# A change to a kernel

A Trainium2 kernel in raw Bass for eight cores. Each change is traced through the code before it is run; then its result is given, and at the end why.

## The inputs

From the reference program:

~~~python
D_MODEL = 2048
BATCH = 32
SEQ = 256
DEPTH = 1
DEC_BATCH = 8
DEC_SEQ = 1024
PAST_LEN = 256
GRID_W = 64
HEAD_DIM = 128
N_HEADS_TOTAL = D_MODEL // HEAD_DIM
N_HEADS_A = N_HEADS_TOTAL // 2
N_HEADS_B = N_HEADS_TOTAL - N_HEADS_A
N_KV_B = max(1, N_HEADS_B // 4)
MIX_WIDTH = N_HEADS_TOTAL * HEAD_DIM
WIN_H = 8
WIN_W = 16
D_FF = 5632
ROPE_THETA = 10000.0
EPS = 1e-6
Q_BLOCK = 128
NEG_INF = -1e30
A_WIDTH = N_HEADS_A * HEAD_DIM
B_Q_WIDTH = N_HEADS_B * HEAD_DIM
B_KV_WIDTH = N_KV_B * HEAD_DIM
IN_COLS = 3 * A_WIDTH + B_Q_WIDTH + 2 * B_KV_WIDTH
kernel_name = "hybrid_natten_gqa_dit_step"
def setup_inputs(seed: int = 0) -> dict:
    key = jax.random.key(seed)
    ks = jax.random.split(key, 24)
    f32 = jnp.float32
    nrm = lambda k, s, sc: jax.random.normal(k, s, f32) * sc
    return {
        "x_prompt": nrm(ks[0], (BATCH, SEQ, D_MODEL), 1.0),
        "x_sample": nrm(ks[1], (DEC_BATCH, DEC_SEQ, D_MODEL), 1.0),
        "c": nrm(ks[2], (DEC_BATCH, D_MODEL), 1.0),
        "cache_a_k": nrm(ks[3], (DEC_BATCH, DEPTH, N_HEADS_A, PAST_LEN, HEAD_DIM), 1.0),
        "cache_a_v": nrm(ks[4], (DEC_BATCH, DEPTH, N_HEADS_A, PAST_LEN, HEAD_DIM), 1.0),
        "cache_b_k": nrm(ks[5], (DEC_BATCH, DEPTH, N_KV_B, PAST_LEN, HEAD_DIM), 1.0),
        "cache_b_v": nrm(ks[6], (DEC_BATCH, DEPTH, N_KV_B, PAST_LEN, HEAD_DIM), 1.0),
        "c_ctx": nrm(ks[7], (D_MODEL,), 1.0),
        "w_mod": nrm(ks[8], (DEPTH, D_MODEL, 6 * D_MODEL), D_MODEL ** -0.5),
        "b_mod": nrm(ks[9], (DEPTH, 6 * D_MODEL), 0.01),
        "g_attn_pre": 1.0 + nrm(ks[10], (DEPTH, D_MODEL), 0.01),
        "g_attn_post": 1.0 + nrm(ks[11], (DEPTH, D_MODEL), 0.01),
        "g_ffn_pre": 1.0 + nrm(ks[12], (DEPTH, D_MODEL), 0.01),
        "g_ffn_post": 1.0 + nrm(ks[13], (DEPTH, D_MODEL), 0.01),
        "w_in": nrm(ks[14], (DEPTH, D_MODEL, IN_COLS), D_MODEL ** -0.5),
        "rpb": nrm(ks[15], (DEPTH, N_HEADS_A, 2 * WIN_H - 1, 2 * WIN_W - 1), 0.1),
        "g_qnorm": 1.0 + nrm(ks[16], (DEPTH, HEAD_DIM), 0.01),
        "g_knorm": 1.0 + nrm(ks[17], (DEPTH, HEAD_DIM), 0.01),
        "w_out": nrm(ks[18], (DEPTH, MIX_WIDTH, D_MODEL), MIX_WIDTH ** -0.5),
        "w_up": nrm(ks[19], (DEPTH, D_MODEL, 2 * D_FF), D_MODEL ** -0.5),
        "conv_w": nrm(ks[20], (DEPTH, 3, 2 * D_FF), 3 ** -0.5),
        "conv_b": nrm(ks[21], (DEPTH, 2 * D_FF), 0.01),
        "w_down": nrm(ks[22], (DEPTH, D_FF, D_MODEL), D_FF ** -0.5),
    }
~~~

## The kernel

This version passes the check below. Parts that the changes do not touch are left out, as marked.

~~~python
import numpy as np
from contextlib import ExitStack
import concourse.bass as bass
import concourse.mybir as mybir
from concourse.bass_utils import run_bass_kernel_spmd
F32 = mybir.dt.float32
BF16 = mybir.dt.bfloat16
AF = mybir.ActivationFunctionType
ALU = mybir.AluOpType
AX = mybir.AxisListType
D = 2048
T = 1024
NT = 8
DFF = 5632
EPS = 1e-6
SCALE = 128 ** -0.5
NEG = -30000.0
# ... lines 18 to 24 stand in the diff
        self.eng = eng
        self.fn = fn
        self.deps = []
        self.signal = False
        self.sem = None
        self.val = 0
        self.dma = dma
class Sched:
# ... lines 33 to 35 left out
        self.banks = {}
# ... lines 37 to 79 left out
    def add(self, eng, fn, outs, ins, rk=(), wk=(), dma_sem=None):
        op = Op(eng, fn, dma_sem is not None)
# ... lines 82 to 88 left out
        if op.dma:
            p = self.dma_prev.get(dma_sem)
# ... lines 91 to 93 left out
            c = self.dma_cnt.get(dma_sem, 0) + 16
            self.dma_cnt[dma_sem] = c
            op.sem = dma_sem
            op.val = c
        rd, wr = set(rk), set(wk)
        for lst, dst in ((ins, rd), (outs, wr)):
# ... lines 100 to 112 left out
        ch = ("d", dma_sem) if op.dma else eng
# ... lines 114 to 136 left out
    def emit_block(self, block, sems, dma_sems):
        for eng in COMPUTE:
            c = 0
            for op in self.streams[eng]:
                if not op.dma:
# ... lines 142 to 144 left out
                    op.sem = eng
        S = self
        def run(eng, e):
            known = {}
            for op in S.streams[eng]:
                need = {}
                for d in op.deps:
                    key = ("d", d.sem) if d.dma else ("c", d.sem)
# ... lines 153 to 159 left out
                if op.dma:
                    ins.then_inc(dma_sems[op.sem], 16)
# ... lines 162 to 181 left out
H_AT, OT_AT, W_AT = 0, 32, (64, 80, 96)
B_AT, A_AT = 112, 144
WX_AT, E_AT = 112, 128
S_AT = 172
def build_program(stop_after=None):
    nc = bass.Bass("TRN2", target_bir_lowering=False)
    def din(name, shape):
        DRAM.add(name)
        return nc.dram_tensor(name, list(shape), F32, kind="ExternalInput")
    def dout(name, shape):
        DRAM.add(name)
        return nc.dram_tensor(name, list(shape), F32, kind="ExternalOutput")
# ... lines 194 to 197 left out
    cbk = din("cbk", (2, 256, 128)).ap()
    cbv = din("cbv", (2, 256, 128)).ap()
    w_mod = din("w_mod", (D, 6 * D)).ap()
# ... lines 201 to 207 stand in the diff
    w_up = din("w_up", (D, 2 * DFF)).ap()
    conv_w = din("conv_w", (3, 2 * DFF)).ap()
# ... lines 210 to 212 left out
    ropeR_d = din("ropeR", (128, 2, 8, 32)).ap()
    ropeK_d = din("ropeK", (128, 2, 32)).ap()
    mask_d = din("maskrev", (64, 64)).ap()
    yg = [dout("yp", (T, D)).ap(), dout("ys", (T, D)).ap()]
# ... lines 217 to 222 left out
    S = Sched()
    dsem_keys = []
    def op(eng, method, **kw):
        outs = [kw[k] for k in OUT_KEYS if isinstance(kw.get(k), bass.AP)]
        ins = [kw[k] for k in IN_KEYS if isinstance(kw.get(k), bass.AP)]
        return S.add(eng, lambda e, m=method, kw=kw: CALL[m](e, kw), outs, ins)
    def dma(eng, out, in_, sem, rk=(), wk=()):
# ... lines 230 to 235 stand in the diff
            return es.enter_context(nc.sbuf_tensor(name, list(shape), dt))
        M = sb("M", (128, 200 * 512), BF16)
        identf = sb("identf", (128, 128), F32)
# ... lines 239 to 251 stand in the diff
        PSB = PS[:, :].bitcast(BF16)
        def mb(at, n):
            o = int(at * 512)
            return M[:, o:o + n]
        def mf(at, n):
            o = int(at * 512)
            return M[:, o:o + 2 * n].bitcast(F32)
        ropeR = mf(138, 512).rearrange("p (z t d) -> p z t d", z=2, t=8)
        def bank(b, n=512):
            return PS[:, b * 512:b * 512 + n]
        def bankb(b, n=1024):
            return PSB[:, b * 1024:b * 1024 + n]
# ... lines 264 to 270 stand in the diff
        def mm(out, lhsT, rhs, start, stop, **kw):
# ... lines 272 to 279 left out
        def wadd(name, parts, shape, at, need=()):
            at_of[name] = len(plan)
            plan.append((name, parts, shape, at, need))
# ... lines 283 to 297 left out
        def mark(t):
            tokens.add(t)
            w_pump()
        def w_get(name):
            i = at_of[name]
            assert i < state["issued"], ("not loaded yet", name)
            a, b = plan[i][2]
            return mb(plan[i][3], a * b).rearrange("p (a b) -> p a b", a=a)
# ... lines 306 to 308 left out
        w_mod3 = w_mod.rearrange("(c p) n -> p c n", p=128)
        w_in3 = w_in.rearrange("(c p) n -> p c n", p=128)
        w_out3 = w_out.rearrange("(c p) n -> p c n", p=128)
# ... lines 312 to 314 left out
        IN_COL = {"qA0": 0, "qA1": 512, "kA0": 1024, "kA1": 1536, "vA0": 2048, "vA1": 2560, "qB0": 3072, "qB1": 3584, "kvB": 4096}
        rot = [0]
# ... lines 317 to 357 stand in the diff
        dma("sp", stg0[0:16, :, :], cond.ap().rearrange("r (c p) -> c r p", p=128), "c1")
        for i, (g_d, g_t) in enumerate(((g_qn, gq_bc), (g_kn, gk_bc))):
# ... lines 360 to 366 left out
        condT = mf(192, 32)
        op("dve", "tensor_copy", out=condT, in_=PS[:, 0:32])
# ... lines 369 to 375 stand in the diff
        GSEL = {1: 0, 2: 1, 4: 2, 5: 3}
        mod_home = {}
        def mod_begin(v, at, sem):
            mod_home[v] = (mf(at, 512), mf(at + 2, 512))
            mv, gg = mod_home[v]
# ... lines 381 to 387 stand in the diff
            for cc in range(4):
                for j in range(4):
                    mm(PS[32 * j:32 * j + 32, b * 512:(b + 1) * 512], scT[:, 4 * cq + cc, :], W[:, cc, j * 512:(j + 1) * 512],
                       cc == 0, cc == 3, tile_position=(0, 32 * j))
            w_done(nm)
            op("dve", "tensor_tensor", out=mv, in0=bank(b), in1=mv, op=ALU.add)
            if cq == 3:
                if v in (1, 4):
                    op("dve", "scalar_tensor_tensor", out=mv, in0=mv, scalar=1.0, in1=gg, op0=ALU.add, op1=ALU.mult)
                elif v in (2, 5):
                    op("dve", "tensor_tensor", out=mv, in0=mv, in1=gg, op=ALU.mult)
                if v in (2, 5):
                    vi = 0 if v == 2 else 1
                    for j in range(4):
# ... lines 402 to 412 stand in the diff
            return G
        hT = mb(H_AT, 16384).rearrange("p (c t) -> p c t", c=16)
# ... lines 415 to 420 left out
        def put_raw(t, xn, b0, b1):
# ... lines 422 to 424 left out
            for hf, bb in ((0, b0), (1, b1)):
# ... lines 426 to 429 left out
                else:
                    op("dve", "tensor_copy", out=dst, in_=src)
        def modulate(g, vi, t0, t1):
# ... lines 433 to 444 stand in the diff
                    rs = rstd(ss, 1, 1.0 / D)
                    op("dve", "tensor_scalar", out=xn, in0=xt, scalar1=rs, scalar2=None, op0=ALU.mult)
                if pend is not None:
# ... lines 448 to 469 stand in the diff
        class Side:
            def __init__(self, gen, total):
                self.gen = gen
                self.total = total
                self.t = 0.0
                self.live = True
            def step(self):
                try:
                    self.t += next(self.gen)
                except StopIteration:
                    self.live = False
                return self.live
            def finish(self):
                while self.step():
                    pass
        def corun(main, main_total, side, share=1.0):
            t = 0.0
            t0 = side.t
            want = (side.total - side.t) * share / main_total
            for c in main:
                t += c
                while side.live and side.t - t0 < t * want:
                    if not side.step():
                        break
        def run_all(gen):
            for _ in gen:
                pass
# ... lines 497 to 499 left out
        def views_B():
            return (mb(B_AT, 8192).rearrange("p (h t) -> p h t", h=8), mb(B_AT + 16, 2560).rearrange("p (h t) -> p h t", h=2),
# ... lines 502 to 513 stand in the diff
            else:
                qv, kv, vv = views_B()
            if nm[:2] == "qA" or (nm[:2] == "kA" and g == 1):
                for hh in range(4):
                    for tb in range(2):
                        b = nbank()
# ... lines 520 to 525 stand in the diff
                                op("dve", "tensor_scalar", out=qv[:, hh, tb * 512:(tb + 1) * 512].rearrange("p (r q) -> p r q", q=64),
                                   in0=bank(b).rearrange("p (r q) -> p r q", q=64)[:, :, ::-1], scalar1=SCALE, scalar2=None, op0=ALU.mult)
                            else:
                                op("dve", "tensor_scalar", out=qv[:, hh, tb * 512:(tb + 1) * 512], in0=bank(b), scalar1=SCALE,
                                   scalar2=None, op0=ALU.mult)
# ... lines 531 to 536 stand in the diff
                    icnt[0] += 1
                    ic = icnt[0]
# ... lines 539 to 569 stand in the diff
                if g == 0:
                    op("act", "copy", out=stg, in_=bank(b))
# ... lines 572 to 576 left out
            else:
# ... lines 578 to 600 left out
                if g == 1:
# ... lines 602 to 609 left out
                    for bb in range(2):
                        op("dve", "tensor_tensor", out=o5[:, :, :, bb, :], in0=s5[:, :, :, bb, :], in1=q5[:, :, :, bb, :],
# ... lines 612 to 627 stand in the diff
            pend.append(go)
        def cache_A(half, at, b):
            qv, kv, vv = views_A()
            for ch in range(2):
                dma("pool", vv[:, ch, :, :], cav[4 * half:4 * half + 4, ch * 128:(ch + 1) * 128, :].rearrange("h s d -> s h d"), "cv%d" % ch)
                st = mb(at + ch, 512).rearrange("p (h d) -> p h d", h=4)
                dma("pool", st, cak[4 * half:4 * half + 4, ch * 128:(ch + 1) * 128, :].rearrange("h s d -> s h d"), "ck%d" % ch)
            def go():
                for ch in range(2):
                    st = mb(at + ch, 512)
                    for h in range(4):
# ... lines 639 to 665 stand in the diff
            op("dve", "memset", ap=TM[0:64, :, 8:10, :], constant=NEG)
            op("dve", "memset", ap=TM[64:128, :, 0:1, :], constant=NEG)
            op("dve", "memset", ap=TM[64:128, :, 9:10, :], constant=NEG)
        def attn_A1(heads, half, ready):
# ... lines 670 to 770 left out
        def attn_B(g, sbanks, ozb, ready):
# ... lines 772 to 782 left out
            for i in range(ns + LAG):
                if i < ns:
# ... lines 785 to 787 left out
                    n = u["n"]
# ... lines 789 to 795 stand in the diff
                    u = units[ui]
# ... lines 797 to 804 left out
                    if cs[-1] == last:
                        r = rz[ui % 2][:, 0:n]
                        if g == 0:
                            op("act", "activation", out=r, in_=bank(zb)[:, 0:n], func=AF.Ln)
                            op("act", "activation", out=r, in_=r, func=AF.Exp, scale=-1.0)
                        else:
# ... lines 811 to 881 stand in the diff
            ready = lambda h, qdone=qdone: qdone[0] > h
            sA = Side((attn_A1 if g else attn_A0)(range(4), 1, ready), 52.0 if g else 12.0)
            t = 0.0
            for c in q1():
# ... lines 886 to 888 left out
                while sA.live and sA.t < lim - 1.5 and k < 3:
# ... lines 890 to 898 stand in the diff
            x_t = [mf(160 + 8 * i, 2048) for i in range(2)]
            xn_t = [mb(176 + 4 * i, 2048) for i in range(2)]
            junk = mb(192, 512)
# ... lines 902 to 905 left out
            def out_mm(t, j):
                W = w_get("out%d_%d" % (g, j))
# ... lines 908 to 927 left out
            for t in range(6):
                for j in range(4):
                    out_mm(t, j)
# ... lines 931 to 938 stand in the diff
                for t in (6, 7):
# ... lines 940 to 972 left out
            for qd in range(4):
                for (c0, ncz) in EG:
                    nm = "up%d_%d_%d" % (g, qd, c0)
                    W = w_get(nm)
# ... lines 977 to 998 left out
                    w_done(nm)
# ... lines 1000 to 1014 stand in the diff
                    return order[(dn[0] - 1) % len(order)]
                def down_mm(t, W, b, ks):
                    for k in ks:
                        mm(bank(b), gT[:, k, t * 128:(t + 1) * 128], W[:, k, :], k == 0, k == 10)
                def down_ev(t, j, b, ss=None):
                    f = f_t[t][:, j * 512:(j + 1) * 512]
                    if qd == 0:
                        op("act", "copy", out=f, in_=bank(b))
# ... lines 1023 to 1030 stand in the diff
                        bs = {}
                        pre = min(len(order), NT) if j == 0 else 0
# ... lines 1033 to 1035 left out
                        for t in range(NT):
                            if t < pre:
                                down_mm(t, W, bs[t], (10,))
# ... lines 1039 to 1075 stand in the diff
            S.emit_block(block, sems, dsems)
    return nc
# ... lines 1078 to 1092 left out
    half = 64
# ... lines 1094 to 1101 left out
    cs = np.clip(col - 8, 0, 48)
    valid = (col[None, :] >= cs[:, None]) & (col[None, :] < cs[:, None] + 16)
    mask = np.where(valid, 0.0, NEG).astype(np.float32)[::-1].copy()
    return R, K, mask, np.eye(128, dtype=np.float32)
def _rows(v):
    out = np.zeros((128, 512), np.float32)
# ... lines 1108 to 1113 stand in the diff
           conv_w, conv_b, w_down, _stop_after=None):
    f = lambda a: np.ascontiguousarray(np.asarray(a, dtype=np.float32))
# ... lines 1116 to 1121 left out
    bm = f(b_mod)[0]
    shared = {
# ... lines 1124 to 1130 stand in the diff
    in_maps = []
    for i in range(8):
# ... lines 1133 to 1147 left out
        outs.append(np.concatenate([R[i][n] for i in range(8)], axis=0)[:, None])
    return tuple(np.ascontiguousarray(o, dtype=np.float32) for o in outs)
~~~

## The check

Each version is built for the chip and then run in the instruction-level simulator with its race detector on. The run must end, and the outputs must be finite and agree with the reference within bounds. A version can fail by a data race, a semaphore race, a deadlock, NaN or inf, wrong values, a read of memory that it has not written, or a refusal by the build. The simulator fills memory that was never written with NaN and refuses most reads of bytes that still belong to an earlier tile.

## Change 1, to the kernel above

~~~diff
--- before.py
+++ after.py
@@ -18,7 +18,7 @@
 COMPUTE = ("pe", "act", "dve", "pool")
 IN_KEYS = ("in_", "in0", "in1", "lhsT", "rhs", "identity", "bias", "scale", "scalar", "scalar1", "scalar2")
 OUT_KEYS = ("out", "accum_out", "ap")
-CELL = {"M": 256, "stats": 4, "modcols": 128}
+CELL = {"M": 256, "stats": 4, "fstat": 16, "negB": 4, "modcols": 128}
 class Op:
     __slots__ = ("eng", "fn", "deps", "signal", "sem", "val", "dma")
     def __init__(self, eng, fn, dma):
@@ -201,7 +201,7 @@
     bmodr = din("bmodr", (6, 128, 512)).ap()
     gmodr = din("gmodr", (4, 128, 512)).ap()
     w_in = din("w_in", (D, 4608)).ap()
-    rpbpad = din("rpbpad", (1, 120 * 31 + 128))
+    rpbt = din("rpbt", (64, 8, 960)).ap()
     g_qn = din("g_qnorm", (1, 128))
     g_kn = din("g_knorm", (1, 128))
     w_out = din("w_out", (D, D)).ap()
@@ -230,6 +230,10 @@
         if sem not in dsem_keys:
             dsem_keys.append(sem)
         return S.add(eng, lambda e, o=out, i=in_: e.dma_start(out=o, in_=i), [out], [in_], rk, wk, dma_sem=sem)
+    def dma_add(out, in_, sem, rk=(), wk=()):
+        if sem not in dsem_keys:
+            dsem_keys.append(sem)
+        return S.add("pool", lambda e, o=out, i=in_: e.dma_start(out=o, in_=i, accum_op=ALU.add), [out], [in_], rk, wk, dma_sem=sem)
     with ExitStack() as es:
         es.enter_context(nc.allow_non_contiguous_dma(reason="small strided param loads"))
         def sb(name, shape, dt):
@@ -239,13 +243,14 @@
         identb = sb("identb", (128, 128), BF16)
         modcols = sb("modcols", (128, 4, 2, 16), F32)
         taps = sb("taps", (128, 4, 88), F32)
-        stats = sb("stats", (128, 256), F32)
+        stats = sb("stats", (128, 224), F32)
         epst = sb("epst", (128, 1), F32)
+        fstat = sb("fstat", (128, 32), F32)
         gq_bc = sb("gq_bc", (128, 128), F32)
         gk_bc = sb("gk_bc", (128, 128), F32)
         maskb = sb("maskb", (128, 64), BF16)
         onesb = sb("onesb", (128, 128), BF16)
-        negB = sb("negB", (128, 2), F32)
+        negB = sb("negB", (128, 4), F32)
         scT = sb("scT", (128, 16, 32), BF16)
         ropeK = sb("ropeK_s", (128, 2, 32), F32)
         PS = es.enter_context(nc.psum_tensor("PS", [128, 4096], F32))
@@ -264,7 +269,7 @@
         stat_i = [0]
         def newstat(n=1):
             i = stat_i[0]
-            if i + n > 256:
+            if i + n > 224:
                 i = 0
             stat_i[0] = i + n
             return stats[:, i:i + n]
@@ -317,41 +322,63 @@
         def slot():
             rot[0] += 1
             return W_AT[(rot[0] - 1) % 3]
-        def add_mod(v, cq, at=None):
-            wadd("m%d_%d" % (v, cq), [(w_mod3[:, 4 * cq:4 * cq + 4, v * D:(v + 1) * D], 0, 2048)], (4, 2048), slot() if at is None else at,
-                 ("E0",) if at is not None else ())
+        def add_mod(v, cq, at=None, need=()):
+            wadd("m%d_%d" % (v, cq), [(w_mod3[:, 4 * cq:4 * cq + 4, v * D:(v + 1) * D], 0, 2048)], (4, 2048), slot() if at is None else at, need)
         def add_in(g, nm):
             c0 = IN_COL[nm]
             wadd("in%d%s" % (g, nm), [(w_in3[:, :, c0:c0 + 512], 0, 512)], (16, 512), slot())
+        GROUPS = (1, 0)
         for v in (1, 0):
             for cq in range(4):
                 add_mod(v, cq)
         ORDER = ("qA0", "kA0", "vA0", "kvB", "qB0", "qB1", "kA1", "vA1", "qA1")
-        MODS = [(2, 0), (2, 1), (2, 2), (2, 3), (3, 0), (3, 1), (3, 2), (3, 3)]
-        for g in range(2):
-            for n, nm in enumerate(ORDER):
+        MODS = {"qA0": [], "kA0": [(2, 0)], "vA0": [(2, 1), (2, 2), (2, 3)], "kvB": [(3, 0)], "qB0": [(3, 1)], "qB1": [(3, 2)], "kA1": [(3, 3)],
+                "vA1": [(4, 0)], "qA1": [(4, 1)]}
+        MOD_AT = {(2, 0): 32, (2, 1): 48, (2, 2): 112}
+        early = [("in", "qA0"), ("in", "kA0"), ("m", (2, 0)), ("in", "vA0"), ("m", (2, 1)), ("m", (2, 2)), ("m", (2, 3))]
+        for g in GROUPS:
+            out_at = [0, 0, 0, WX_AT]
+            if g == GROUPS[0]:
+                for kind, what in early:
+                    if kind == "in":
+                        add_in(g, what)
+                    else:
+                        add_mod(*what, MOD_AT.get(what), ("S",) if what == (2, 0) else ())
+            for nm in ORDER[3 if g == GROUPS[0] else 0:]:
                 add_in(g, nm)
-                if g == 0 and n < 8:
-                    add_mod(*MODS[n])
-            for j in range(4):
-                wadd("out%d_%d" % (g, j), [(w_out3[:, :, j * 512:(j + 1) * 512], 0, 512)], (16, 512), slot() if j < 3 else WX_AT,
-                     () if j < 3 else ("X%d" % g,))
-            if g == 0:
-                for cq in range(4):
-                    add_mod(4, cq, E_AT)
+                if g == GROUPS[0]:
+                    for m in MODS[nm]:
+                        add_mod(*m)
+            s0 = [slot() for _ in range(3)]
+            if g == GROUPS[0]:
+                homes = (s0[0], s0[2], s0[1], WX_AT)
+            else:
+                homes = (s0[0], s0[1], s0[2], WX_AT)
+            def add_out(j):
+                wadd("out%d_%d" % (g, j), [(w_out3[:, :, j * 512:(j + 1) * 512], 0, 512)], (16, 512), homes[j], ("X%d" % g,) if j == 3 else ())
+            add_out(0)
+            if g != GROUPS[0]:
+                add_out(1)
+            add_out(3)
+            if g == GROUPS[0]:
+                add_mod(4, 2, E_AT, ("X%d" % g,))
+                add_out(1)
+            add_out(2)
+            if g == GROUPS[0]:
+                add_mod(4, 3, E_AT)
             for qd in range(4):
                 for (c0, ncz) in EG:
                     i0 = 11 * qd + c0
                     first = qd == 0 and c0 == 0
                     wadd("up%d_%d_%d" % (g, qd, c0), [(w_up3[:, :, i0 * 128:(i0 + ncz) * 128], 0, ncz * 128),
                                                       (w_up3[:, :, DFF + i0 * 128:DFF + (i0 + ncz) * 128], 256, 256 + ncz * 128)],
-                         (16, 512), E_AT if first else slot(), ("E%d" % g,) if first else ())
+                         (16, 512), E_AT if first else slot(), ("X%d" % g,) if first else ())
                 for j in range(4):
-                    at4 = g == 1 and qd == 3 and j == 3
+                    at4 = g == GROUPS[1] and qd == 3 and j == 3
                     wadd("dn%d_%d_%d" % (g, qd, j), [(w_dn3[:, 11 * qd:11 * qd + 11, j * 512:(j + 1) * 512], 0, 512)], (11, 512),
-                         H_AT if at4 else slot(), ("H1",) if at4 else ())
-                    if g == 0 and qd == 0:
-                        add_mod(5, j)
+                         H_AT if at4 else slot(), ("HL",) if at4 else ())
+                    if g == GROUPS[0] and j == 0:
+                        add_mod(5, qd)
         w_pump()
         dma("sp", identf[:], ident_d, "c0")
         stg0 = mf(190, 256).rearrange("p (r q) -> p r q", r=2)
@@ -369,7 +396,7 @@
         op("act", "activation", out=scT[:, :, 0:2].rearrange("p c r -> p r c"), in_=condT.rearrange("p (r c) -> p r c", r=2),
            func=AF.Silu)
         op("act", "mul", out=gq_bc[:], in_=gq_bc[:], mul=SCALE)
-        mqk = newstat(2)
+        mqk = negB[:, 2:4]
         op("dve", "tensor_reduce", out=mqk[:, 0:1], in_=gq_bc[:], axis=AX.X, op=ALU.max, apply_absolute_value=True)
         op("dve", "tensor_reduce", out=mqk[:, 1:2], in_=gk_bc[:], axis=AX.X, op=ALU.max, apply_absolute_value=True)
         op("dve", "tensor_scalar", out=negB[:, 0:1], in0=mqk[:, 0:1], scalar1=mqk[:, 1:2], scalar2=-128.0, op0=ALU.mult, op1=ALU.mult)
@@ -381,7 +408,7 @@
             dma("sp", mv, bmodr[v], "bm%d" % sem)
             if v in GSEL:
                 dma("sp", gg, gmodr[GSEL[v]], "gm%d" % sem)
-        def mod_block(v, cq, b):
+        def mod_block(v, cq, b, later=None):
             nm = "m%d_%d" % (v, cq)
             W = w_get(nm)
             mv, gg = mod_home[v]
@@ -402,11 +429,16 @@
                         dma("sp", modrows.ap()[vi, :, j * 512:(j + 1) * 512], mv[32 * j:32 * j + 2, :], "mr%d" % j,
                             wk=[("modrows", vi, j)])
                 else:
-                    vi = {1: 0, 0: 1, 4: 2, 3: 3}[v]
-                    for k in range(4):
-                        op("pe", "transpose", out=bank(b)[:, k * 128:(k + 1) * 128], in_=mv[:, k * 128:(k + 1) * 128], identity=identf[:])
-                    src = bank(b).rearrange("p (k j r) -> p r j k", k=4, j=4)[:, 0:2, :, :]
-                    op("dve", "tensor_copy", out=modcols[:, vi, :, :].rearrange("p g (j k) -> p g j k", j=4), in_=src)
+                    def columns(tb):
+                        vi = {1: 0, 0: 1, 4: 2, 3: 3}[v]
+                        for k in range(4):
+                            op("pe", "transpose", out=bank(tb)[:, k * 128:(k + 1) * 128], in_=mv[:, k * 128:(k + 1) * 128], identity=identf[:])
+                        src = bank(tb).rearrange("p (k j r) -> p r j k", k=4, j=4)[:, 0:2, :, :]
+                        op("dve", "tensor_copy", out=modcols[:, vi, :, :].rearrange("p g (j k) -> p g j k", j=4), in_=src)
+                    if later is None:
+                        columns(b)
+                    else:
+                        later.append(columns)
         def load_gate(vi, g, at, sem):
             G = mf(at, 2048)
             dma("sp", G, bass.AP(modrows, (vi * 2 + g) * D, [[0, 128], [1, D]]), sem, rk=[("modrows", vi, j) for j in range(4)])
@@ -433,12 +465,12 @@
             for c in range(16):
                 op("dve", "tensor_scalar", out=hT[:, c, t0:t1], in0=hT[:, c, t0:t1], scalar1=modcols[:, vi, g, c:c + 1],
                    scalar2=modcols[:, vi + 1, g, c:c + 1], op0=ALU.mult, op1=ALU.add)
-        def norm1(g, x_at, xn_at, tb):
+        def norm1(g, x_at, xn_ats, tb):
             pend = None
             for t in range(NT + 1):
                 if t < NT:
                     xt = mf(x_at + 8 * (t % 2), 2048)
-                    xn = mb(xn_at + 4 * (t % 2), 2048)
+                    xn = mb(xn_ats[t % 2], 2048)
                     dma("sp", xt, xg[g][t * 128:(t + 1) * 128, :], "x%d" % (t % 2))
                     ss = newstat()
                     op("act", "activation", out=xn, in_=xt, func=AF.Square, accum_out=ss)
@@ -448,22 +480,19 @@
                     put_raw(t - 1, pend, *tb[(t - 1) % len(tb)])
                 pend = xn
                 yield 1.0
-        def final(g, G, x_at, junk, pre=None):
-            f_of = f_tiles()
+        def final(g, G, f_of, ss_of):
             for t in range(NT):
-                yield from final_tile(g, t, G, mf(x_at + 8 * (t % 2), 2048), junk, f_of[t])
-        def final_tile(g, t, G, x2, junk, f, ss4=None):
-            dma("sp", x2, yg[g][t * 128:(t + 1) * 128, :], "x%d" % (t % 2), rk=[("y", g, t)])
+                yield from final_tile(g, t, G, f_of[t], ss_of[t], 1)
+        def final_tile(g, t, G, f, ss4, parts):
             ss = newstat()
-            if ss4 is None:
-                op("act", "activation", out=junk, in_=f, func=AF.Square, accum_out=ss)
-            else:
-                op("dve", "tensor_reduce", out=ss, in_=ss4, axis=AX.X, op=ALU.add)
+            op("dve", "tensor_reduce", out=ss, in_=ss4, axis=AX.X, op=ALU.add)
             rs = rstd(ss, 1, 1.0 / D)
             yield 1.0
-            op("dve", "scalar_tensor_tensor", out=f, in0=f, scalar=rs, in1=G, op0=ALU.mult, op1=ALU.mult)
-            op("dve", "tensor_tensor", out=f, in0=f, in1=x2, op=ALU.add)
-            dma("sp", yg[g][t * 128:(t + 1) * 128, :], f, "yo%d" % (t % 2), wk=[("y", g, t)])
+            w = D // parts
+            for k in range(parts):
+                cs = slice(k * w, (k + 1) * w)
+                op("dve", "scalar_tensor_tensor", out=f[:, cs], in0=f[:, cs], scalar=rs, in1=G[:, cs], op0=ALU.mult, op1=ALU.mult)
+                dma_add(yg[g][t * 128:(t + 1) * 128, cs], f[:, cs], "yo%d" % ((t * parts + k) % 4), rk=[("y", g, t)], wk=[("y", g, t, k)])
             yield 1.0
         def f_tiles():
             return [mf(OT_AT + 8 * t, 2048) if t < 4 else mf(112 + 8 * (t - 4), 2048) for t in range(NT)]
@@ -502,12 +531,28 @@
                     mb(B_AT + 21, 2560).rearrange("p (c h d) -> p c h d", c=10, h=2))
         dcnt = [0]
         icnt = [0]
-        def dense_in(g, nm, dbanks, tbanks, mod=None):
+        LAG = 2
+        pend = []
+        def flush(banks):
+            while pend:
+                pend.pop(0)(banks[len(pend) % len(banks)])
+        def dense_in(g, nm, dbanks, tbanks=None, mods=()):
             W = w_get("in%d%s" % (g, nm))
-            pend = []
+            mods = list(mods)
+            nmods = len(mods)
             def nbank():
                 dcnt[0] += 1
                 return dbanks[dcnt[0] % len(dbanks)]
+            def mid():
+                if len(pend) >= LAG:
+                    if tbanks is not None:
+                        pend.pop(0)(tbanks[icnt[0] % len(tbanks)])
+                    else:
+                        pend.pop(0)(dbanks[(dcnt[0] + 1) % len(dbanks)])
+            def mod_at(n):
+                while mods and n >= 8 * (nmods - len(mods) + 1) // nmods:
+                    v, cq = mods.pop(0)
+                    mod_block(v, cq, nbank(), pend)
             if nm[1] == "A":
                 half = int(nm[2])
                 qv, kv, vv = views_A()
@@ -520,6 +565,7 @@
                         for c in range(16):
                             mm(bank(b), W[:, c, hh * 128:(hh + 1) * 128], hT[:, c, tb * 512:(tb + 1) * 512], c == 0, c == 15)
                             if c == 7:
+                                mid()
                                 yield 1.75
                         if nm[0] == "q":
                             if g == 1:
@@ -531,6 +577,7 @@
                         else:
                             op("act", "copy", out=kv[:, hh, 256 + tb * 512:256 + (tb + 1) * 512], in_=bank(b))
                         yield 1.75
+                        mod_at(2 * hh + tb + 1)
             else:
                 for t in range(NT):
                     b = nbank()
@@ -539,31 +586,24 @@
                     for c in range(16):
                         mm(bank(b), hT[:, c, t * 128:(t + 1) * 128], W[:, c, :], c == 0, c == 15)
                         if c == 7:
+                            mid()
                             yield 1.75
-                    evict_tok(g, nm, t, b, ic, qv, kv, vv, pend, tbanks)
-                    while len(pend) > 1:
-                        pend.pop(0)()
+                    evict_tok(g, nm, t, b, ic, qv, kv, vv)
                     yield 1.75
-                while pend:
-                    pend.pop(0)()
+                    mod_at(t + 1)
             w_done("in%d%s" % (g, nm))
-            if mod is not None:
-                mod_block(mod[0], mod[1], 3)
-            yield 0.5
-        def evict_tok(g, nm, t, b, ic, qv, kv, vv, pend, tbanks):
+            yield 0.1
+        def evict_tok(g, nm, t, b, ic, qv, kv, vv):
             sq_b, s0 = t // 2, (t % 2) * 128
-            if g == 0:
-                k3 = ic % 3
-                stg, tmpb, sq = mf(S_AT + 2 * k3, 512), mb(S_AT + 6 + k3, 512), mf(S_AT + 9 + 2 * (ic % 2), 512)
-            else:
-                k3 = ic % 2
-                stg, tmpb, sq = mf(140 + 2 * k3, 512), mb(194 + k3, 512), mf(196 + 2 * k3, 512)
+            at = OT_AT + 16 if g else 186 if nm in ("kA0", "vA0") else S_AT
+            k3 = ic % 3
+            stg, tmpb, sq = mf(at + 2 * k3, 512), mb(at + 6 + k3, 512), mf(at + 9 + 2 * (ic % 2), 512)
             if nm[:2] == "kA":
                 h0 = 4 * int(nm[2])
                 op("act", "copy", out=stg, in_=bank(b))
                 dma("sp", sak[sq_b, h0:h0 + 4, s0:s0 + 128, :].rearrange("h s d -> s h d"), stg.rearrange("p (h d) -> p h d", h=4), "st%d" % k3)
                 op("dve", "tensor_copy", out=tmpb, in_=stg)
-                trs(g, tmpb, 4, kv[:, :, 256 + t * 128:256 + (t + 1) * 128], ic, pend, tbanks)
+                trs(g, tmpb, 4, kv[:, :, 256 + t * 128:256 + (t + 1) * 128], ic)
             elif nm[:2] == "vA":
                 h0 = 4 * int(nm[2])
                 vdst = vv[:, 2 + t, :, :]
@@ -612,16 +652,15 @@
                            op=ALU.subtract if bb == 0 else ALU.add)
                 if isq:
                     hq = 4 * int(nm[2])
-                    trs(g, tmpb, 4, qv[:, hq:hq + 4, t * 128:(t + 1) * 128], ic, pend, tbanks)
+                    trs(g, tmpb, 4, qv[:, hq:hq + 4, t * 128:(t + 1) * 128], ic)
                 else:
-                    trs(g, tmpb, 2, kv[:, :, 256 + t * 128:256 + (t + 1) * 128], ic, pend, tbanks)
-        def trs(g, src, nh, dst, ic, pend, tbanks):
-            tb = tbanks[ic % len(tbanks)]
-            def go():
+                    trs(g, tmpb, 2, kv[:, :, 256 + t * 128:256 + (t + 1) * 128], ic)
+        def trs(g, src, nh, dst, ic):
+            def go(tb):
                 for i in range(nh):
                     tr(bankb(tb)[:, i * 128:(i + 1) * 128], src[:, i * 128:(i + 1) * 128])
                 s3 = bankb(tb)[:, 0:nh * 128].rearrange("p (h t) -> p h t", h=nh)
-                if g == 0 and ic % 2:
+                if g == 1 or ic % 2:
                     op("act", "copy", out=dst, in_=s3)
                 else:
                     op("dve", "tensor_copy", out=dst, in_=s3)
@@ -639,27 +678,40 @@
                         tr(bankb(b)[:, h * 256 + ch * 128:h * 256 + (ch + 1) * 128], st[:, h * 128:(h + 1) * 128])
                 op("act", "copy", out=kv[:, :, 0:256], in_=bankb(b).rearrange("p (h t) -> p h t", h=4))
             return go
-        def cache_B(at, b):
+        def cache_B(at, nat, b):
             qv, kv, vv = views_B()
             for ch in range(2):
-                dma("pool", vv[:, ch, :, :], cbv[:, ch * 128:(ch + 1) * 128, :].rearrange("h s d -> s h d"), "cv%d" % ch)
+                dma("pool", vv[:, ch, :, :], cbv[:, ch * 128:(ch + 1) * 128, :].rearrange("h s d -> s h d"), "bv%d" % ch)
                 st = mb(at + ch * 0.5, 256).rearrange("p (h d) -> p h d", h=2)
-                dma("pool", st, cbk[:, ch * 128:(ch + 1) * 128, :].rearrange("h s d -> s h d"), "ck%d" % ch)
+                dma("pool", st, cbk[:, ch * 128:(ch + 1) * 128, :].rearrange("h s d -> s h d"), "bk%d" % ch)
             def go():
+                kn = newstat(4)
                 for ch in range(2):
                     st = mb(at + ch * 0.5, 256)
                     for h in range(2):
                         tr(bankb(b)[:, h * 256 + ch * 128:h * 256 + (ch + 1) * 128], st[:, h * 128:(h + 1) * 128])
+                        op("act", "activation", out=mb(nat, 128), in_=st[:, h * 128:(h + 1) * 128], func=AF.Square,
+                           accum_out=kn[:, 2 * ch + h:2 * ch + h + 1])
                 op("act", "copy", out=kv[:, :, 0:256], in_=bankb(b)[:, 0:512].rearrange("p (h t) -> p h t", h=2))
+                wide, mx = mf(nat + 0.25, 128), newstat()
+                op("dve", "tensor_reduce", out=mx, in_=kn, axis=AX.X, op=ALU.max)
+                op("dve", "tensor_copy", out=wide, in_=mx.to_broadcast([128, 128]))
+                op("pe", "transpose", out=bank(b)[:, 0:128], in_=wide, identity=identf[:])
+                nb, ln = newstat(), newstat()
+                op("dve", "tensor_reduce", out=nb, in_=bank(b)[:, 0:128], axis=AX.X, op=ALU.max)
+                op("act", "activation", out=ln, in_=nb, func=AF.Ln, bias=epst[:, 0:1], scale=128.0)
+                op("act", "activation", out=nb, in_=ln, func=AF.Exp, scale=0.5)
+                op("dve", "tensor_scalar", out=nb, in0=nb, scalar1=negB[:, 2:3], scalar2=-1.0, op0=ALU.mult, op1=ALU.mult)
+                op("dve", "tensor_tensor", out=negB[:, 1:2], in0=nb, in1=negB[:, 0:1], op=ALU.min)
             return go
         TB = mb(S_AT, 4096).rearrange("p (h m k) -> p h m k", h=4, m=16)
         TM = mb(S_AT + 8, 2560).rearrange("p (h m k) -> p h m k", h=4, m=10)
-        def bias_tables(half):
+        def bias_load(half):
             op("dve", "memset", ap=TB[:, :, :, :], constant=0.0)
-            for h in range(4):
-                for i in range(2):
-                    dma("pool", TB[i * 64:(i + 1) * 64, h, i:i + 15, :],
-                        bass.AP(rpbpad, 64 - 48 + (4 * half + h) * 15 * 31, [[1, 64], [31, 15], [1, 64]]), "tb%d" % (2 * h + i))
+            for i in range(2):
+                dma("pool", mb(S_AT, 4096).rearrange("p (h a) -> p h a", h=4)[i * 64:(i + 1) * 64, :, i * 64:i * 64 + 960],
+                    rpbt[:, 4 * half:4 * half + 4, :], "tb%d" % i)
+        def bias_mask():
             TB3 = mb(S_AT, 4096).rearrange("p (a k) -> p a k", k=64)
             op("dve", "tensor_tensor", out=TB3, in0=TB3, in1=maskb[:, :].unsqueeze(1).to_broadcast([128, 64, 64]), op=ALU.add)
             op("dve", "tensor_copy", out=TM[:, :, :, :], in_=TB[:, :, 3:13, :])
@@ -789,7 +841,7 @@
                     for a, c in enumerate(steps[i][1]):
                         mm(bank(b)[:, a * n:(a + 1) * n], kv[:, u["h"] // 4, u["chunks"][c][0]:u["chunks"][c][0] + 128],
                            qv[:, u["h"], u["q0"]:u["q0"] + n], True, True)
-                    op("act", "activation", out=PTc[i % 4], in_=bank(b), func=AF.Exp, bias=negB[:, 0:1], scale=1.0)
+                    op("act", "activation", out=PTc[i % 4], in_=bank(b), func=AF.Exp, bias=negB[:, g:g + 1], scale=1.0)
                     yield 0.22
                 if i >= LAG:
                     ui, cs = steps[i - LAG]
@@ -811,71 +863,79 @@
                             op("dve", "reciprocal", out=r, in_=bank(zb)[:, 0:n])
                         op("dve", "tensor_tensor", out=OT[:, 8 + u["h"], u["q0"]:u["q0"] + n], in0=bank(ob)[:, 0:n], in1=r, op=ALU.mult)
                     yield 0.44
+        g = GROUPS[0]
         mod_begin(1, 160, 0)
         mod_begin(0, 164, 1)
-        n1 = Side(norm1(0, 172, 112, [(4, 5), (6, 7)]), 9.0)
+        n1 = Side(norm1(g, 144, (112, 116), [(4, 5), (6, 7)]), 9.0)
         for v in (1, 0):
             for cq in range(4):
                 n1.step()
                 mod_block(v, cq, 2 + cq % 2)
         n1.finish()
-        modulate(0, 0, 0, 1024)
-        tst = mf(188, 512).rearrange("p (j q) -> p j q", j=4)
+        modulate(g, 0, 0, 1024)
+        tst = mf(192, 512).rearrange("p (j q) -> p j q", j=4)
         dma("sp", tst[0:88, 0:3, :], conv_w.rearrange("j (c p) -> c j p", p=128), "c4")
         dma("sp", tst[0:88, 3:4, :], conv_b.rearrange("j (c p) -> c j p", p=128), "c5")
-        for j in range(4):
-            op("pe", "transpose", out=PS[:, 512 + j * 88:512 + (j + 1) * 88], in_=tst[0:88, j, :], identity=identf[0:88, 0:88])
-        op("dve", "tensor_copy", out=taps[:, :, :], in_=PS[:, 512:512 + 352].rearrange("p (j c) -> p j c", j=4))
         dma("pool", maskb[0:64, :], mask_d, "c6")
         dma("pool", maskb[64:128, :], mask_d, "c7")
         dma("sp", ropeK[:], ropeK_d, "c9")
-        for g in range(2):
+        dma("sp", ropeR, ropeR_d, "c8")
+        cgoA = cache_A(0, 194, 0)
+        cgoB = cache_B(198, 196, 1)
+        bias_load(0)
+        mark("S")
+        for g in GROUPS:
             x_d, y_d = xg[g], yg[g]
-            if g == 0:
-                mod_begin(2, 138, 0)
-                mod_begin(3, 196, 1)
-                mods = iter(MODS)
-                nxt = lambda: next(mods)
-                for nm in ("qA0", "kA0", "vA0"):
-                    run_all(dense_in(0, nm, (4, 5, 6, 7), (0, 1), nxt()))
-                mod = {nm: m for nm, m in zip(ORDER, MODS)}
-                sA = Side(attn_A0(range(4), 0, lambda h: True), 12.0)
-                for k, nm in enumerate(("kvB", "qB0", "qB1")):
-                    corun(dense_in(0, nm, (6, 7), (1,), mod[nm]), 28.5, sA, 1.0 / (3 - k))
-                sA.finish()
-                sB = Side(attn_B(0, (0, 1), ((4, 5),), lambda h: True), 28.0)
-                for k, nm in enumerate(("kA1", "vA1")):
-                    corun(dense_in(0, nm, (6, 7), (2,), mod[nm]), 28.5, sB, 1.0 / (2 - k))
-                sB.finish()
+            first = g == GROUPS[0]
+            mods = MODS if first else {nm: () for nm in ORDER}
+            if first:
+                mod_begin(2, 186, 0)
+                mod_begin(3, OT_AT + 14, 1)
             else:
-                G2 = load_gate(1, 0, 176, "gt")
-                sF = Side(final(0, G2, 184, mb(172, 2048)), 16.0)
-                for k, nm in enumerate(("qA0", "kA0", "vA0")):
-                    corun(dense_in(1, nm, (4, 5, 6, 7), (0, 1)), 28.5, sF, 1.0 / (3 - k))
+                G2 = load_gate(1, GROUPS[0], 172, "gt")
+                sF = Side(final(GROUPS[0], G2, f_tiles(), fss), 16.0)
+            for k, nm in enumerate(("qA0", "kA0", "vA0")):
+                gen = dense_in(g, nm, (4, 5, 6, 7), (0, 1), mods[nm])
+                if first:
+                    run_all(gen)
+                else:
+                    corun(gen, 28.5, sF, 1.0 / (3 - k))
+                if first and k == 0:
+                    for j in range(4):
+                        op("pe", "transpose", out=PS[:, 512 + j * 88:512 + (j + 1) * 88], in_=tst[0:88, j, :], identity=identf[0:88, 0:88])
+                    op("dve", "tensor_copy", out=taps[:, :, :], in_=PS[:, 512:512 + 352].rearrange("p (j c) -> p j c", j=4))
+                if first and k == 1:
+                    cgoA()
+                    cgoB()
+                    bias_mask()
+            if not first:
                 sF.finish()
-                dma("sp", ropeR, ropeR_d, "c8")
-                cgo = cache_A(0, 194, 4)
-                bias_tables(0)
-                cgo()
-                cgo = cache_B(198, 4)
-                sA = Side(attn_A1(range(4), 0, lambda h: True), 32 * 1.5 + 4)
-                cgo()
-                for k, nm in enumerate(("kvB", "qB0", "qB1")):
-                    corun(dense_in(1, nm, (6, 7), (4,)), 28.5, sA, 1.0 / (3 - k))
-                sA.finish()
-                cgo = cache_A(1, 194, 5)
-                bias_tables(1)
-                sB = Side(attn_B(1, (0, 1), ((2, 3), (4, 5)), lambda h: True), 106.0)
-                for k, nm in enumerate(("kA1", "vA1")):
-                    corun(dense_in(1, nm, (6, 7), (2,)), 28.5, sB, 1.0 / (2 - k))
-                    if k == 0:
-                        cgo()
-                sB.finish()
+            flush((0, 1))
+            sA = Side((attn_A1 if g else attn_A0)(range(4), 0, lambda h: True), 32 * 1.5 + 4 if g else 12.0)
+            for k, nm in enumerate(("kvB", "qB0", "qB1")):
+                corun(dense_in(g, nm, (6, 7), None, mods[nm]), 28.5, sA, 1.0 / (3 - k))
+                if first and k == 2:
+                    mod_begin(4, OT_AT + 8, 0)
+            sA.finish()
+            flush((6, 7))
+            if g:
+                cgo = cache_A(1, 194, 7)
+                bias_load(1)
+                sB = Side(attn_B(g, (0, 1), ((2, 3), (4, 5)), lambda h: True), 106.0)
+            else:
+                sB = Side(attn_B(g, (0, 1), ((4, 5), (2, 3)), lambda h: True), 28.0)
+            for k, nm in enumerate(("kA1", "vA1")):
+                corun(dense_in(g, nm, (6, 7), None, mods[nm]), 28.5, sB, 1.0 / (2 - k))
+                if k == 0 and g:
+                    cgo()
+                    bias_mask()
+            sB.finish()
+            flush((6, 7))
             mark("X%d" % g)
             qdone = [0]
             def q1(g=g, qdone=qdone):
                 n = 0
-                for c in dense_in(g, "qA1", (6, 7), (1,)):
+                for c in dense_in(g, "qA1", (6, 7), None, mods["qA1"]):
                     n += 1
                     qdone[0] = n // 4
                     yield c
@@ -890,9 +950,6 @@
                     sA.step()
                     k += 1
             qdone[0] = 99
-            mark("E%d" % g)
-            if g == 0:
-                mod_begin(4, 196, 0)
             sA.finish()
             G1 = load_gate(0, g, 184, "gt")
             o_t = [mf(144 + 8 * i, 2048) for i in range(2)]
@@ -931,8 +988,8 @@
                     if j == 2 and t > 0:
                         put_raw(t - 1, xn_t[(t - 1) % 2], 6, 7)
                 chain(t)
-                if g == 0 and t < 4:
-                    mod_block(4, t, 5)
+                if first and t in (0, 2):
+                    mod_block(4, 2 + t // 2, 5)
                 if t == 5:
                     modulate(g, 2, 0, 512)
             for j in range(4):
@@ -1000,15 +1057,18 @@
                 last = qd == 3
                 b_last = 4 * ((ecnt[0] - 1) % 2)
                 order = [4 - b_last + k for k in range(4)] + [b_last + k for k in range(4)]
-                if g == 0 and last:
-                    side = Side(norm1(1, 184, 176, [(6, 7)]), 9.0)
+                if first and last:
+                    side = Side(norm1(GROUPS[1], 184, (180, 166), [(6, 7)]), 9.0)
                     order = [b for b in order if b < 6]
-                if g == 0 and qd == 0:
-                    mod_begin(5, 168, 0)
+                if first:
                     order = [b for b in order if b != 3]
-                if g == 1 and last:
-                    mark("H1")
-                    G2 = load_gate(1, 1, 168, "gt")
+                    if qd == 0:
+                        mod_begin(5, 168, 0)
+                if not first and last:
+                    mark("HL")
+                    G2 = load_gate(1, g, 168, "gt")
+                if last:
+                    fss = {t: fstat[:, 4 * t:4 * t + 4] for t in range(NT)}
                 dn = [0]
                 def nb():
                     dn[0] += 1
@@ -1023,8 +1083,8 @@
                     else:
                         op("dve", "tensor_tensor", out=f, in0=bank(b), in1=f, op=ALU.add)
                     if ss is not None:
-                        op("act", "activation", out=mb(176, 512), in_=f, func=AF.Square, accum_out=ss[:, j:j + 1])
-                if not (g == 1 and last):
+                        op("act", "activation", out=mb(179, 512) if not first else mb(170, 512), in_=f, func=AF.Square, accum_out=ss[:, j:j + 1])
+                if first or not last:
                     for j in range(4):
                         nm = "dn%d_%d_%d" % (g, qd, j)
                         W = w_get(nm)
@@ -1039,37 +1099,35 @@
                             else:
                                 bs[t] = nb()
                                 down_mm(t, W, bs[t], range(11))
-                            down_ev(t, j, bs[t])
+                            down_ev(t, j, bs[t], fss[t] if last else None)
                             if side is not None and (j * 8 + t) % 3 == 2:
                                 side.step()
                         w_done(nm)
-                        if g == 0 and qd == 0:
-                            mod_block(5, j, 3)
+                        if first and j == 0:
+                            mod_block(5, qd, 3)
                     if side is not None:
                         side.finish()
                         side = None
-                        modulate(1, 0, 0, 1024)
+                        modulate(GROUPS[1], 0, 0, 1024)
                 else:
-                    Ws = [w_get("dn1_3_%d" % j) for j in range(3)]
                     for t0 in (0, 2, 4, 6, 7):
                         ts = (t0, t0 + 1) if t0 < 6 else (t0,)
-                        sss = {t: newstat(4) for t in ts}
                         bs = {}
                         if t0 == 0:
                             for j in range(3):
                                 for t in ts:
                                     bs[t, j] = nb()
-                                    down_mm(t, w_get("dn1_3_%d" % j), bs[t, j], range(10))
+                                    down_mm(t, w_get("dn%d_3_%d" % (g, j)), bs[t, j], range(10))
                         for j in range(4):
                             for t in ts:
                                 if (t, j) in bs:
-                                    down_mm(t, w_get("dn1_3_%d" % j), bs[t, j], (10,))
+                                    down_mm(t, w_get("dn%d_3_%d" % (g, j)), bs[t, j], (10,))
                                 else:
                                     bs[t, j] = nb()
-                                    down_mm(t, w_get("dn1_3_%d" % j), bs[t, j], range(11))
-                                down_ev(t, j, bs[t, j], sss[t])
+                                    down_mm(t, w_get("dn%d_3_%d" % (g, j)), bs[t, j], range(11))
+                                down_ev(t, j, bs[t, j], fss[t])
                         for t in ts:
-                            run_all(final_tile(1, t, G2, mf(184 + 8 * (t % 2), 2048), None, f_t[t], sss[t]))
+                            run_all(final_tile(g, t, G2, f_t[t], fss[t], 2))
         sems = {e: es.enter_context(nc.semaphore("s_" + e)) for e in COMPUTE}
         dsems = {k: es.enter_context(nc.semaphore("d_" + k)) for k in dsem_keys}
         with nc.Block() as block:
@@ -1108,6 +1166,10 @@
     for j in range(4):
         out[32 * j:32 * j + 2] = v[j * 512:(j + 1) * 512]
     return out
+def _bias_rows(rpb):
+    flat = np.pad(rpb.reshape(-1), 64)
+    p, h, m, k = np.ogrid[0:64, 0:8, 0:15, 0:64]
+    return np.ascontiguousarray(flat[16 + h * 465 + m * 31 + p + k].reshape(64, 8, 960))
 _PROG = {}
 def kernel(x_prompt, x_sample, c, cache_a_k, cache_a_v, cache_b_k, cache_b_v, c_ctx, w_mod, b_mod,
            g_attn_pre, g_attn_post, g_ffn_pre, g_ffn_post, w_in, rpb, g_qnorm, g_knorm, w_out, w_up,
@@ -1124,7 +1186,7 @@
         "w_mod": f(w_mod)[0], "bmodr": np.stack([_rows(bm[v * D:(v + 1) * D]) for v in range(6)]),
         "gmodr": np.stack([_rows(f(a)[0]) for a in (g_attn_pre, g_attn_post, g_ffn_pre, g_ffn_post)]),
         "w_in": f(w_in)[0],
-        "rpbpad": np.pad(f(rpb).reshape(-1), 64)[None, :].copy(), "g_qnorm": f(g_qnorm), "g_knorm": f(g_knorm),
+        "rpbt": _bias_rows(f(rpb)), "g_qnorm": f(g_qnorm), "g_knorm": f(g_knorm),
         "w_out": f(w_out)[0], "w_up": f(w_up)[0], "conv_w": f(conv_w)[0], "conv_b": f(conv_b), "w_down": f(w_down)[0],
         "ident": ident, "ropeR": R, "ropeK": K, "maskrev": mask,
     }
~~~

### Trace

1. The diff, in order.
 - CELL gains fstat and negB. Input rpbpad becomes rpbt (64,8,960).
 - dma_add is an accumulating DMA on pool. stats shrinks to 224, fstat (128,32) is new, negB has four columns.
 - The weight plan runs GROUPS (1, 0). Early mod weights sit at MOD_AT 32, 48 and 112, the first gated on "S".
 - mqk moves into negB[:,2:4]. mod_block can defer its transposes.
 - norm1 takes two xn homes. The final step uses dma_add and sums from fstat.
 - dense_in keeps a shared pend list. evict_tok staging moves.
 - cache_B computes a second softmax bound into negB[:,1:2]. bias_tables splits in two.
 - The main sequence is reordered, with new homes for mods 2, 3 and 4. The down stage fills fstat per tile. The host builds rpbt.

2. Space. M takes 200*512*2 = 204800 B per partition. The others are 512+256+512+1408+896+4+128+512+512+128+256+16+1024+256 = 6420 B. The total is 211220 B, against about 208 KiB = 212992 B usable. stats loses 128 B, fstat adds 128 B and negB adds 8 B. It fits.

3. Does the new bias table give the old numbers? The old offset was 64-48 + (4*half+h)*465 + partition + 31*m + k. The new index is `16 + h * 465 + m * 31 + p + k`. The largest is 16+3255+434+63+63 = 3831, inside 3848. The destination `i * 64:i * 64 + 960` is rows i to i+14 of 64, as before. It casts fp32 to bf16 on pool, and the Trainium skill's DMA page gives casts to SWDGE. Equal.

4. Does `dma_add` read y before it is written? It carries `rk=[("y", g, t)]`, the key the removed x2 load used to read the same rows. It is issued from pool, where the skill allows accumulation. Parts k touch disjoint columns, so no two accumulates share bytes. Closed by that key, as far as the printed lines go; the writer's lines are left out.

5. Is negB column 1 written before attn_B with g=1? `cgoB()` runs after kA0, and attn_B(1) starts after qB1. cgoB also reads negB[:,2:3] and [:,0:1], both written at startup. PSUM bank 1 is read by the vector engine only. Closed by call order and the tracker, which makes the later reader wait.

6. Map of M while group 1 runs first. One unit is 512 bf16 elements; `mf(at, 512)` is 1024 bf16, two units.
 - hT 0 to 32; weight slots 64, 80, 96, sixteen units each.
 - norm1 x 144 to 160, xn 112 and 116; mod homes 160 to 168.
 - tst 192 to 194; cache_A staging 194 and 195; cache_B scratch 196 to 196.75 and staging 198 to 199.
 - TB and TM 172 to 185; mod 2 home 186 to 190.
 These do not collide with each other at the times used.

7. Now the early weights. `MOD_AT = {(2, 0): 32, (2, 1): 48, (2, 2): 112}`. One mod block has shape (4, 2048), that is 8192 elements, sixteen units. So m2_0 fills 32 to 48, m2_1 fills 48 to 64, m2_2 fills 112 to 128. `mod_begin(3, OT_AT + 14, 1)` puts mv of v=3 at `mf(46, 512)`, units 46 to 48. Does m2_0 still occupy 46 to 48 when that DMA is added?

8. The order of calls: `mark("S")`, then the loop, then `mod_begin(2, 186, 0)`, `mod_begin(3, OT_AT + 14, 1)`, then qA0, then kA0, whose MODS entry is (2, 0). Thus mod_block(2,0) reads 32 to 48 only inside kA0, after mod_begin(3) was added. `mark` adds the token and calls w_pump. By then all eight blocks of v=1 and v=0 have been consumed, so qA0 (slot 96) and kA0 (slot 64) have free homes and m2_0 waits only for "S". The body of w_pump is left out. If it issues every entry whose home is free and whose need is met, the m2_0 load is added at the mark and the bias DMA comes after it.

9. Contents after that. Tracking on M makes the bias DMA wait for the load, so there is no unordered access; the later write wins. Units 46 and 47 are cc=3, columns 1024 to 2047 of m2_0. They now hold fp32 words of bmodr[3], read by PE as bf16. `_rows` leaves zeros except partitions 32j and 32j+1, each with 512 values of b_mod. Column 1024+2q reads the low 16 bits of a random fp32 number. Its bf16 exponent field is bits 14 to 7 of the mantissa, all ones in about 1 of 256. Over 2048 distinct values about eight are inf or NaN, and others are as large as 1e38.

10. Where that goes: mod_block(2,0) with cq=0 multiplies `scT[:, 4 * cq + cc, :]` by these columns and adds the result to mv. v=2 is the gate, sent to modrows and loaded as G1 for both groups. A NaN or inf in a gate column reaches the sample outputs, and later the prompt rows.

11. If the unseen pump issued m2_0 only later, the load would come after the bias DMA. Units 46 to 48 would then hold weights, and v=3 would add bf16 pairs read as fp32 in place of b_mod. That is finite but wrong. No order gives both tiles their data.

12. A second place: `mod_begin(4, OT_AT + 8, 0)` puts mod 4 at 40 to 44, and its blocks run until out tiles 0 and 2. attn_B writes `OT[:, 8 + u["h"], ...]`, so the A heads take eight rows before that. If OT starts at OT_AT with two units per head, heads 4 and 5 are 40 to 44. These would be written by the second half of attention A before (4,2) and (4,3). The OT definition and the A attention writes are left out, so this stays secondary.

13. Weighing: the overlap of units 46 to 48 in steps 7 to 11 is on printed numbers and damages data on every schedule. The tracker orders it, so no race is expected. With the load issued at the mark, the damaged weights are reinterpreted fp32 mantissas, and the forecast is NaN or inf by way of the gate. The fallback is finite wrong values.

Verdict before the run: it produces NaN or inf (chance of passing: 6 in 100).

### Result

The version produced NaN or inf.

~~~text
NonfiniteError: M has 8 nan elements, 0.01220703125%
~~~

## Trying a fix

Steps 7 to 9: one 128 by 512 operand of `M` holds 65536 elements, so 8 are 0.01220703125%, about the predicted count. Same slip: step 12's mod 4, likely, and mod 5 (168 to 172), overwritten in the last quarter by xn 166 and junk 170 before block (5, 3).

~~~diff
--- before.py
+++ after.py
@@ -378,6 +378,6 @@
                     wadd("dn%d_%d_%d" % (g, qd, j), [(w_dn3[:, 11 * qd:11 * qd + 11, j * 512:(j + 1) * 512], 0, 512)], (11, 512),
                          H_AT if at4 else slot(), ("HL",) if at4 else ())
-                    if g == GROUPS[0] and j == 0:
-                        add_mod(5, qd)
+                    if g == GROUPS[0] and qd == 0:
+                        add_mod(5, j)
         w_pump()
         dma("sp", identf[:], ident_d, "c0")
@@ -891,5 +891,4 @@
             if first:
                 mod_begin(2, 186, 0)
-                mod_begin(3, OT_AT + 14, 1)
             else:
                 G2 = load_gate(1, GROUPS[0], 172, "gt")
@@ -909,4 +908,5 @@
                     cgoB()
                     bias_mask()
+                    mod_begin(3, 196, 1)
             if not first:
                 sF.finish()
@@ -915,6 +915,4 @@
             for k, nm in enumerate(("kvB", "qB0", "qB1")):
                 corun(dense_in(g, nm, (6, 7), None, mods[nm]), 28.5, sA, 1.0 / (3 - k))
-                if first and k == 2:
-                    mod_begin(4, OT_AT + 8, 0)
             sA.finish()
             flush((6, 7))
@@ -930,4 +928,6 @@
                     cgo()
                     bias_mask()
+                    flush((6, 7))
+                    mod_begin(4, 196, 0)
             sB.finish()
             flush((6, 7))
@@ -1104,6 +1104,6 @@
                                 side.step()
                         w_done(nm)
-                        if first and j == 0:
-                            mod_block(5, qd, 3)
+                        if first and qd == 0:
+                            mod_block(5, j, 3)
                     if side is not None:
                         side.finish()
~~~

Mod 3 takes 196 to 198 once `cgoB` has released it. The flush after kA1 reads it for the last time, then mod 4 takes 196 to 200, its old home. Mod 5 again ends in the first quarter, before xn 166 and junk 170 are written. No space is added, and the weight plan keeps its count. The left-out attention scratch could touch 196 to 200, though the old group 0 kept mod 3 there; another hidden overlap remains possible. Chance of passing: 72 in 100.

The patched version passed the check.

The run confirms that the patched homes together pass; no hunk was tested alone, and nothing ran on a chip. The patch cures the overlap by moving mod 3. It gives up spreading the mod 5 blocks over the quarters, and mod 4's loads, which reuse mod 3's home and stand after the added `flush((6, 7))`, wait for mod 3's last read there, after kA1. That 196 to 200 is free of attention scratch rests on left-out lines.

## Why change 1 failed

The rule: a fixed home in M may be written for another tile only after the last read of what it holds, because the tracker orders overlapping writes but keeps just one content. It follows from the printed units and call order. Before the change, (2, 0) had a rotating slot and mod 3 stood at 196.

For mod 5 the same rule was kept before the change: its blocks ended in quarter 0, and `norm1`'s xn and the junk of `down_ev` lay from 176 up. The change stretched its life into the last quarter and moved xn to 166 and junk to 170.

A chip would be harmed as well: the overwritten weights enter the gate of v = 2 (loaded as G1), whatever the checker does (not run).

The trace in hindsight. Steps 7 to 9 decided it; their units, columns and the 1-in-256 estimate hold. Step 9's 2048 distinct values lie in two operands: each has 1024 of them, every one on two partitions, so about eight bad elements per operand are expected.

The run stopped at an operand in M, before step 10's outputs. NaN there supports the order of load first, so step 11's finite branch, left open because w_pump is left out, was not met.

Step 5 is false in "PSUM bank 1 is read by the vector engine only": cgoB also has `op("act", "copy", out=kv[:, :, 0:256], in_=bankb(b)...`, with b = 1.

Step 12 rested on left-out OT lines. The patched version moves mod 4 away, so the doubt is gone there, but no run tested it alone. The trace missed the mod 5 overlap in the last quarter.

To carry over. When a change moves a tile in a hand-mapped buffer, or lengthens the life of a tile there, list every other tile placed in those units and check for each pair that the later tile's first write comes after the earlier tile's last read; dependency tracking orders an overlap but does not prevent overwriting.
